# Layer-0 expert-row accumulation split between TensorE and VectorE for the first two tiles, with its slot and semaphore counts

A Trainium2 kernel in raw Bass, reviewed for correctness before it was run.

## The reference

~~~python
import jax, jax.numpy as jnp
from jax import lax
import numpy as np
D_MODEL = 1024
BATCH = 1
SEQ = 512
DEPTH = 2
DEC_BATCH = 8
DEC_SEQ = 1
PAST_LEN = 1024
PAGE_SIZE = 128
N_EVEN = (DEPTH + 1) // 2
N_ODD = DEPTH // 2
D_CONV = D_MODEL // 2
CONV_W = 3
N_HEADS_B = 8
HEAD_DIM_B = (D_MODEL // 2) // N_HEADS_B
D_ATT = N_HEADS_B * HEAD_DIM_B
DILATED_PAIRS = ((128, 1), (512, 4), (2048, 16))
WINDOW_MAX = max(w for w, _ in DILATED_PAIRS)
ATT_BLOCK = 128
NEG_INF = -1e30
POOL_WINDOWS = (2, 4, 8, 16)
POOL_GROUP = D_MODEL // len(POOL_WINDOWS)
POOL_STATE = max(POOL_WINDOWS) - 1
PEER_HEADS = 8
PEER_QDIM = 256
PEER_HALF = PEER_QDIM // 2
N_KEYS = 128
N_EXPERTS = N_KEYS * N_KEYS
PEER_TOPK = 16
PEER_CHUNK = 256
NORM_EPS = 1e-6
kernel_name = 'hybrid_conv_dilated_pool_peer_step'
def rms_norm(x, g):
    x32 = x.astype(jnp.float32)
    r = lax.rsqrt(jnp.mean(x32 * x32, axis=-1, keepdims=True) + NORM_EPS)
    return (x32 * r).astype(x.dtype) * g
def split_projection(h, w_in):
    p = h @ w_in
    cuts = [D_CONV, 2 * D_CONV, 3 * D_CONV, 3 * D_CONV + D_ATT, 3 * D_CONV + 2 * D_ATT]
    return jnp.split(p, cuts, axis=-1)
def gated_short_conv(gate_b, u_hist, conv_w):
    T = gate_b.shape[1]
    y = conv_w[0] * u_hist[:, 0:T]
    for i in range(1, CONV_W):
        y = y + conv_w[i] * u_hist[:, i:i + T]
    return gate_b * y
def to_heads(t):
    return t.reshape(t.shape[0], t.shape[1], N_HEADS_B, HEAD_DIM_B)
def dilated_branch_prompt(q, k, v, window, dil):
    b, S, H, hd = q.shape
    n_back = window // dil
    L = S // dil
    nb = -(-L // ATT_BLOCK)
    pad_end = nb * ATT_BLOCK - L
    def residues(t):
        return t.reshape(b, L, dil, H, hd).transpose(0, 2, 1, 3, 4).reshape(b * dil, L, H, hd)
    qb = jnp.pad(residues(q), ((0, 0), (0, pad_end), (0, 0), (0, 0))).reshape(b * dil, nb, ATT_BLOCK, H, hd)
    def band(t):
        tb = jnp.pad(residues(t), ((0, 0), (ATT_BLOCK, pad_end), (0, 0), (0, 0)))
        tb = tb.reshape(b * dil, nb + 1, ATT_BLOCK, H, hd)
        return jnp.concatenate([tb[:, :-1], tb[:, 1:]], axis=2)
    kb, vb = band(k), band(v)
    s = jnp.einsum('bnqhd,bnkhd->bnhqk', qb, kb)
    qi = jnp.arange(ATT_BLOCK)[:, None]
    ki = jnp.arange(2 * ATT_BLOCK)[None, :]
    dist = qi + ATT_BLOCK - ki
    key_pos = (jnp.arange(nb) * ATT_BLOCK - ATT_BLOCK)[:, None, None] + ki[None]
    mask = ((dist >= 0) & (dist <= n_back))[None] & (key_pos >= 0)
    s = jnp.where(mask[None, :, None], s, NEG_INF)
    m = jnp.max(s, axis=-1, keepdims=True)
    p = jnp.exp(s - m)
    den = jnp.sum(p, axis=-1)
    o = jnp.einsum('bnhqk,bnkhd->bnqhd', p, vb) / den.transpose(0, 1, 3, 2)[..., None]
    lse = (m[..., 0] + jnp.log(den)).transpose(0, 1, 3, 2)
    o = o.reshape(b * dil, nb * ATT_BLOCK, H, hd)[:, :L]
    lse = lse.reshape(b * dil, nb * ATT_BLOCK, H)[:, :L]
    o = o.reshape(b, dil, L, H, hd).transpose(0, 2, 1, 3, 4).reshape(b, S, H, hd)
    lse = lse.reshape(b, dil, L, H).transpose(0, 2, 1, 3).reshape(b, S, H)
    return o, lse
def dilated_branch_sample(q, k_all, v_all, window, dil, wb):
    T = q.shape[1]
    n_back = window // dil
    idx = wb + jnp.arange(T)[:, None] - jnp.arange(n_back + 1)[None, :] * dil
    valid = idx >= 0
    idx = jnp.maximum(idx, 0)
    kg = k_all[:, idx]
    vg = v_all[:, idx]
    s = jnp.einsum('bthd,btjhd->bhtj', q, kg)
    s = jnp.where(valid[None, None], s, NEG_INF)
    m = jnp.max(s, axis=-1, keepdims=True)
    p = jnp.exp(s - m)
    den = jnp.sum(p, axis=-1)
    o = jnp.einsum('bhtj,btjhd->bthd', p, vg) / den.transpose(0, 2, 1)[..., None]
    lse = (m[..., 0] + jnp.log(den)).transpose(0, 2, 1)
    return o, lse
def combine_branches(branches):
    o = jnp.stack([br[0] for br in branches])
    lse = jnp.stack([br[1] for br in branches])
    wts = jax.nn.softmax(lse, axis=0)
    return jnp.sum(wts[..., None] * o, axis=0)
def even_mixer_prompt(h, w_in, conv_w, w_out):
    b, S, _ = h.shape
    gate_b, gate_c, xv, q, k, v = split_projection(h, w_in)
    u_hist = jnp.pad(gate_c * xv, ((0, 0), (CONV_W - 1, 0), (0, 0)))
    y_a = gated_short_conv(gate_b, u_hist, conv_w)
    q, k, v = to_heads(q), to_heads(k), to_heads(v)
    qf = q.astype(jnp.float32) * HEAD_DIM_B ** -0.5
    kf, vf = k.astype(jnp.float32), v.astype(jnp.float32)
    y_b = combine_branches([dilated_branch_prompt(qf, kf, vf, w, d) for w, d in DILATED_PAIRS])
    y_b = y_b.reshape(b, S, D_ATT).astype(h.dtype)
    out = jnp.concatenate([y_a, y_b], axis=-1) @ w_out
    wb = min(WINDOW_MAX, S)
    return out, u_hist[:, -(CONV_W - 1):], k[:, S - wb:], v[:, S - wb:]
def even_mixer_sample(h, conv_state, k_state, v_state, w_in, conv_w, w_out):
    b, T, _ = h.shape
    gate_b, gate_c, xv, q, k, v = split_projection(h, w_in)
    u_hist = jnp.concatenate([conv_state.astype(h.dtype), gate_c * xv], axis=1)
    y_a = gated_short_conv(gate_b, u_hist, conv_w)
    q, k, v = to_heads(q), to_heads(k), to_heads(v)
    wb = k_state.shape[1]
    k_all = jnp.concatenate([k_state.astype(h.dtype), k], axis=1)
    v_all = jnp.concatenate([v_state.astype(h.dtype), v], axis=1)
    qf = q.astype(jnp.float32) * HEAD_DIM_B ** -0.5
    kf, vf = k_all.astype(jnp.float32), v_all.astype(jnp.float32)
    y_b = combine_branches([dilated_branch_sample(qf, kf, vf, w, d, wb) for w, d in DILATED_PAIRS])
    y_b = y_b.reshape(b, T, D_ATT).astype(h.dtype)
    out = jnp.concatenate([y_a, y_b], axis=-1) @ w_out
    return out, u_hist[:, -(CONV_W - 1):], k_all[:, -wb:], v_all[:, -wb:]
def pool_mix(u, pool_w, pool_b, pool_scale, n_out):
    b, L, _ = u.shape
    u32 = u.astype(jnp.float32)
    csum = jnp.concatenate([jnp.zeros_like(u32[:, :1]), jnp.cumsum(u32, axis=1)], axis=1)
    rows = jnp.arange(1, L + 1, dtype=jnp.float32)
    groups = []
    for g, w in enumerate(POOL_WINDOWS):
        c = csum[:, :, g * POOL_GROUP:(g + 1) * POOL_GROUP]
        lagged = jnp.pad(c[:, :L + 1 - w], ((0, 0), (w - 1, 0), (0, 0)))
        mean = (c[:, 1:] - lagged) / jnp.minimum(rows, w)[None, :, None]
        groups.append(mean - u32[:, :, g * POOL_GROUP:(g + 1) * POOL_GROUP])
    y = jnp.stack(groups, axis=2)[:, L - n_out:].astype(u.dtype)
    y = jnp.einsum('btgc,gcd->btgd', y, pool_w) + pool_b
    return y.reshape(b, n_out, D_MODEL) * pool_scale
def peer_ffn(h, wq, subkeys, u_tab, v_tab):
    b, T, D = h.shape
    n = b * T
    chunk = min(PEER_CHUNK, n)
    n_chunks = -(-n // chunk)
    hc = jnp.pad(h.reshape(n, D), ((0, n_chunks * chunk - n), (0, 0))).reshape(n_chunks, chunk, D)
    sk = subkeys.astype(jnp.float32)
    def retrieve(hb):
        q = (hb @ wq).astype(jnp.float32).reshape(chunk, PEER_HEADS, 2, PEER_HALF)
        s = jnp.einsum('nhcd,hckd->nhck', q, sk)
        sv, si = lax.top_k(s, PEER_TOPK)
        cand = (sv[:, :, 0, :, None] + sv[:, :, 1, None, :]).reshape(chunk, PEER_HEADS, PEER_TOPK * PEER_TOPK)
        cs, ci = lax.top_k(cand, PEER_TOPK)
        i1 = jnp.take_along_axis(si[:, :, 0], ci // PEER_TOPK, axis=-1)
        i2 = jnp.take_along_axis(si[:, :, 1], ci % PEER_TOPK, axis=-1)
        expert = i1 * N_KEYS + i2
        g = jax.nn.softmax(cs, axis=-1)
        act = jax.nn.gelu(jnp.einsum('nd,nhkd->nhk', hb, u_tab[expert]).astype(jnp.float32), approximate=False)
        return jnp.einsum('nhk,nhkd->nd', (g * act).astype(hb.dtype), v_tab[expert])
    out = lax.map(retrieve, hc)
    return out.reshape(n_chunks * chunk, D)[:n].reshape(b, T, D)
def setup_inputs(seed: int = 0) -> dict:
    key = jax.random.key(seed)
    ks = jax.random.split(key, 20)
    f32 = jnp.float32
    wb = min(WINDOW_MAX, PAST_LEN)
    def nrm(k, shape, scale):
        return jax.random.normal(k, shape, f32) * scale
    return {
        'x_prompt': nrm(ks[0], (BATCH, SEQ, D_MODEL), 1.0),
        'x_sample': nrm(ks[1], (DEC_BATCH, DEC_SEQ, D_MODEL), 1.0),
        'state_conv': nrm(ks[2], (N_EVEN, DEC_BATCH, CONV_W - 1, D_CONV), 1.0),
        'state_win_k': nrm(ks[3], (N_EVEN, DEC_BATCH, wb, N_HEADS_B, HEAD_DIM_B), 1.0),
        'state_win_v': nrm(ks[4], (N_EVEN, DEC_BATCH, wb, N_HEADS_B, HEAD_DIM_B), 1.0),
        'state_pool': nrm(ks[5], (N_ODD, DEC_BATCH, POOL_STATE, D_MODEL), 1.0),
        'norm_mix': 1.0 + nrm(ks[6], (DEPTH, D_MODEL), 0.1),
        'w_in_ab': nrm(ks[7], (N_EVEN, D_MODEL, 3 * D_CONV + 3 * D_ATT), D_MODEL ** -0.5),
        'conv_w': nrm(ks[8], (N_EVEN, CONV_W, D_CONV), 0.5),
        'w_out_ab': nrm(ks[9], (N_EVEN, D_CONV + D_ATT, D_MODEL), (D_CONV + D_ATT) ** -0.5),
        'pool_w': nrm(ks[10], (N_ODD, len(POOL_WINDOWS), POOL_GROUP, POOL_GROUP), POOL_GROUP ** -0.5),
        'pool_b': nrm(ks[11], (N_ODD, len(POOL_WINDOWS), POOL_GROUP), 0.01),
        'pool_scale': 1.0 + nrm(ks[12], (N_ODD, D_MODEL), 0.1),
        'norm_ffn': 1.0 + nrm(ks[13], (DEPTH, D_MODEL), 0.1),
        'peer_wq': nrm(ks[14], (DEPTH, D_MODEL, PEER_HEADS * PEER_QDIM), D_MODEL ** -0.5),
        'peer_subkeys': nrm(ks[15], (DEPTH, PEER_HEADS, 2, N_KEYS, PEER_HALF), PEER_HALF ** -0.5),
        'peer_u': nrm(ks[16], (DEPTH, N_EXPERTS, D_MODEL), D_MODEL ** -0.5),
        'peer_v': nrm(ks[17], (DEPTH, N_EXPERTS, D_MODEL), 0.2),
        'norm_final': 1.0 + nrm(ks[18], (D_MODEL,), 0.1),
    }
def reference(x_prompt, x_sample, state_conv, state_win_k, state_win_v, state_pool,
              norm_mix, w_in_ab, conv_w, w_out_ab, pool_w, pool_b, pool_scale,
              norm_ffn, peer_wq, peer_subkeys, peer_u, peer_v, norm_final):
    xp, xs = x_prompt, x_sample
    conv_p, conv_s, wk_p, wk_s, wv_p, wv_s, pool_p, pool_s = [], [], [], [], [], [], [], []
    for l in range(DEPTH):
        hp = rms_norm(xp, norm_mix[l])
        hs = rms_norm(xs, norm_mix[l])
        if l % 2 == 0:
            e = l // 2
            op, cp, kp, vp = even_mixer_prompt(hp, w_in_ab[e], conv_w[e], w_out_ab[e])
            osm, cs, ksm, vsm = even_mixer_sample(hs, state_conv[e], state_win_k[e], state_win_v[e],
                                                  w_in_ab[e], conv_w[e], w_out_ab[e])
            conv_p.append(cp); conv_s.append(cs)
            wk_p.append(kp); wk_s.append(ksm)
            wv_p.append(vp); wv_s.append(vsm)
        else:
            o = l // 2
            op = pool_mix(hp, pool_w[o], pool_b[o], pool_scale[o], hp.shape[1])
            pool_p.append(hp[:, -POOL_STATE:])
            hcat = jnp.concatenate([state_pool[o].astype(hs.dtype), hs], axis=1)
            osm = pool_mix(hcat, pool_w[o], pool_b[o], pool_scale[o], hs.shape[1])
            pool_s.append(hcat[:, -POOL_STATE:])
        xp = xp + op
        xs = xs + osm
        xp = xp + peer_ffn(rms_norm(xp, norm_ffn[l]), peer_wq[l], peer_subkeys[l], peer_u[l], peer_v[l])
        xs = xs + peer_ffn(rms_norm(xs, norm_ffn[l]), peer_wq[l], peer_subkeys[l], peer_u[l], peer_v[l])
    y_prompt = rms_norm(xp, norm_final)
    y_sample = rms_norm(xs, norm_final)
    return (y_prompt, y_sample, jnp.stack(conv_p), jnp.stack(conv_s), jnp.stack(wk_p), jnp.stack(wk_s),
            jnp.stack(wv_p), jnp.stack(wv_s), jnp.stack(pool_p), jnp.stack(pool_s))
_drawn_inputs = setup_inputs
def setup_inputs(seed=0):
    import zlib
    import numpy as np
    out = dict(_drawn_inputs(seed))
    spreads = {}
    factors = {'pool_b': 6.141}
    for name, (base, spread) in spreads.items():
        noise = np.random.default_rng([zlib.crc32(name.encode()), seed]).standard_normal(out[name].shape)
        drawn = base * np.exp(spread * noise) if base else spread * noise
        out[name] = __import__('jax').numpy.asarray(drawn.astype(out[name].dtype))
    for name, factor in factors.items():
        out[name] = (out[name] * factor).astype(out[name].dtype)
    return out
~~~

## The kernel before

This version passed the check below.

Parts that the change does not touch are left out, as marked.

~~~python
import concourse.bass as bass
from concourse import mybir
from concourse.alu_op_type import AluOpType as ALU
from contextlib import ExitStack
import math
f32 = mybir.dt.float32
u32 = mybir.dt.uint32
i32 = mybir.dt.int32
ACT = mybir.ActivationFunctionType
AX = mybir.AxisListType
P = 128
D = 1024
KD = D // P
SEQ = 512
T = SEQ // P
B = 8
L = 2
NH = 8
HD = 64
DA = NH * HD
CA = DA // P
PAST = 1024
PH = 8
HC = 2 * PH
NK = 128
NE = NK * NK
TOP = 16
EPS = 1e-6
NEG = -1e30
LOWEST = -3.0e38
POOL_W = (2, 4, 8, 16)
NG = len(POOL_W)
GW = D // NG
PS = max(POOL_W) - 1
WC = P
NW = 3
BT = T // 2
BN = BT * P
HT_N = BN + B
NB = 5
ACC_BANK = 6
ROW_BANK = 4
U_SLOTS = 5
V_SLOTS = 8
DIAGS = 4
SETS = 4
PAIRS = TOP // 2
LOW = PH * B
SAMPLE_ROWS = 65
LOC = (P, P, SAMPLE_ROWS)
TASKS = T * PH + 1
NORMS = ((1, 2, 0), (1, 2, 0), (3, 4), (3, 4), (1, 2), (1, 2), (3, 4, 0), (3, 4, 0), (1,), (2,), (3,), (4,), (0,))
FINAL = 8
def has_sample(l, b):
    return (l, b) in ((0, 0), (1, 1))
def pieces(l, b):
    out = []
    e = 4 * l + 2 * b
    def norm(e):
        out.extend([(("squares", e), 2), (("normed", e), 2)])
    def transposed(e):
        for j in range(BT):
            for half in range(2):
                out.append((("hT", e, j, half), 1))
        if has_sample(l, b):
            out.append((("hT", e, "s", 0), 1))
    norm(e)
    if (l, b) == (0, 0):
# ... lines 69 to 81 left out
        for m in range(BT * NH + 1):
            out.append((("attend", b, m), 0.9))
            out.append((("exp", b, m + 1), 0.9))
            if m < 8:
                out.append((gated[m], 2.8))
            elif 8 < m < 13:
                out.append((gated[m - 1], 2.8))
            out.append((("count", b, m + 1), 0.9))
            if m < 8:
                out.append((("qrep", m), 1))
            elif m == 8:
                out.append((("tails", b), 1))
                out.append((("weights",), 1))
# ... lines 95 to 99 left out
        for half in range(2):
            for j in range(BT):
                out.append((("wt", b, j, half), 1))
            if b == 0:
                out.append((("wt", b, "s", half), 1))
    elif l == 0:
        transposed(e)
        for kind in "qk":
# ... lines 108 to 154 left out
EARLY = 4
# ... lines 156 to 159 left out
AHEAD = TOP // 2
HALF = TOP // 2
def searched_at(task):
    return (task - 1) * TOP - AHEAD
def agenda():
# ... lines 165 to 178 left out
    for at, todo in found.items():
        for piece in todo:
            if piece[0] == "sc":
                l, b, hc = piece[1:]
                assert at + TOP + 1 < searched_at(l * TASKS + b * BT * PH + hc // 2), piece
    return found
AGENDA = agenda()
def closing():
    found = {}
    for t in range(T - 1):
        found[TASKS + (t + 1) * PH, 6] = [("squares", FINAL + t)]
        found[TASKS + (t + 1) * PH, 10] = [("normed", FINAL + t)]
    found[L * TASKS - 1, 8] = [("squares", FINAL + T - 1)]
    return found
CLOSING = closing()
def is_sample(tau):
    return tau % TASKS == T * PH
def steps(tau):
    return PAIRS if is_sample(tau) else TOP
def first(tau):
    return tau * TOP - tau // TASKS * (TOP - PAIRS)
def places(tau, k):
    n = TOP // steps(tau)
    return range(k * n, (k + 1) * n)
def jobs_of(piece):
    kind = piece[0]
    if kind in ("hT", "p", "v", "kn", "wo", "wt", "skT", "pp", "pps", "pl", "q", "sc"):
        return [piece]
    if kind == "small":
        return [("conv_state",), ("conv_w",)]
    if kind == "own":
        return [("kns",), ("qns",)]
    if kind == "tails":
        return [("us",)] if piece[1] == 0 else [("utail",)]
    if kind == "attend":
        b, m = piece[1:]
        out = []
        if m + 1 < BT * NH:
            out.append(("s", b, m + 1))
        if 0 <= m < BT * NH:
            out.append(("pT", b, m))
        if m >= 1 and (m - 1) % NH == NH - 1:
            out.append(("yT", b, (m - 1) // NH))
        return out
# ... lines 223 to 241 left out
def build(nc, x_prompt, x_sample, state_conv, state_win_k, state_win_v, state_pool, norm_mix, w_in_ab,
# ... lines 243 to 245 left out
    JOBS = psum_jobs()
    ctx = ExitStack()
    with ctx:
        def sb(name, shape, dt=f32):
            return ctx.enter_context(nc.sbuf_tensor(name, shape, dt))
        def sem(name):
            return ctx.enter_context(nc.semaphore(name))
        X = sb("X", [P, T + 1, D])
        H = sb("H", [P, (T + 1) * D])
        Hv = H[:, :].rearrange("p (s d) -> p s d", d=D)
        HT = sb("HT", [P, KD, HT_N])
        SC = sb("SC", [P, T * HC * NK + 2 * NK])
        RING = sb("RING", [P, (U_SLOTS + V_SLOTS) * D])
        WCH = sb("WCH", [P, NW, KD, WC])
        KT = sb("KT", [P, CA, SEQ])
        VN = sb("VN", [P, T, DA])
        YT = sb("YT", [P, KD, HT_N])
        SKT = sb("SKT", [P, HC, NK])
        G = sb("G", [P, D])
        hrep = sb("hrep", [P, D])
        ident = sb("ident", [P, P])
        COUNT = sb("COUNT", [P, T, P])
        MASKED = sb("MASKED", [P, T, P])
        POOL_CUR = sb("POOL_CUR", [P, NG, P])
        POOL_PREV = sb("POOL_PREV", [P, NG, P])
        POOL_FIRST = sb("POOL_FIRST", [P, NG, P])
        POOL_STATE_M = sb("POOL_STATE_M", [P, NG, B])
        POOL_NEW_M = sb("POOL_NEW_M", [P, NG, B])
# ... lines 274 to 288 left out
        W = sb("W", [P, 4 * 2 * NK])
# ... lines 290 to 311 left out
        KV = 3 * DA
# ... lines 313 to 327 left out
        UW = BN + 2
# ... lines 329 to 333 left out
        Y = SC[:, o:o + 2 * DA].rearrange("p (a n) -> p a n", a=2)
        S = H[:, 3 * D:4 * D].rearrange("p (a n) -> p a n", a=2)
        PT = H[:, 4 * D:5 * D].rearrange("p (a n) -> p a n", a=2)
# ... lines 337 to 355 left out
        POOL_STEPS = 8 + 5 * NG
# ... lines 357 to 359 left out
        SP_ = SC[:, o:o + 2 * P + SAMPLE_ROWS]
        o += 2 * P + SAMPLE_ROWS
        SPT = SC[:, o:o + 3 * B * NH].rearrange("p (t n) -> p t n", t=3)
        assert o + 3 * B * NH <= T * HC * NK
        CHUNKS = chunk_list()
        PSUM = ctx.enter_context(nc.psum_tensor("PSUM", [P, 8, 512], f32))
        row = PSUM[:, ROW_BANK:ROW_BANK + 2, :].rearrange("p a n -> p (a n)")
        bank_full = [sem(f"bank_full{b}") for b in range(NB)]
        bank_emptied = [sem(f"bank_emptied{b}") for b in range(NB)]
# ... lines 369 to 387 left out
        dve_chain = sem("dve_chain")
        squares_ready = sem("squares_ready")
        root_ready = sem("root_ready")
        rows_normed = sem("rows_normed")
        kv_cleared = sem("kv_cleared")
        max_ready = sem("max_ready")
        exp_ready = sem("exp_ready")
        probs_ready = sem("probs_ready")
        y_done = sem("y_done")
        y_normed = sem("y_normed")
        k_scored = sem("k_scored")
        sy_done = sem("sy_done")
        sy_moved = sem("sy_moved")
        sprobs_ready = sem("sprobs_ready")
        smax_ready = sem("smax_ready")
        sexp_ready = sem("sexp_ready")
        u_landed = [sem(f"u_landed{s}") for s in range(U_SLOTS)]
        v_landed = [sem(f"v_landed{s}") for s in range(V_SLOTS)]
        prev_saved = sem("prev_saved")
        u_freed = sem("u_freed")
        v_freed = sem("v_freed")
        idx_ready = sem("idx_ready")
        cs_ready = sem("cs_ready")
        gates_exp = sem("gates_exp")
        gelu_done = sem("gelu_done")
        gate_ready = sem("gate_ready")
        diag_ready = sem("diag_ready")
        acc_added = sem("acc_added")
        def bank(name):
            return PSUM[:, JOBS[name][0], :]
        def wait_full(eng, name):
            b, use = JOBS[name]
            eng.wait_ge(bank_full[b], use + 1)
        def emptied(ins, name):
            ins.then_inc(bank_emptied[JOBS[name][0]], 1)
        def wait_emptied(eng, name):
            b, use = JOBS[name]
            eng.wait_ge(bank_emptied[b], use + 1)
        def task(l, i, h):
            return l * TASKS + i * PH + h
        def sample_task(l):
            return l * TASKS + T * PH
        def unit(l, n):
            return l * (T + 1) + n
# ... lines 432 to 439 left out
        def _(sp):
# ... lines 441 to 444 left out
            def load_chunk(n):
                piece = CHUNKS[n]
                if piece[0] == "p":
                    src = w_in_ab[0, "bcxqk".index(piece[2]) * CA + piece[3]]
                elif piece[0] == "v":
                    src = w_in_ab[0, 5 * CA + piece[2]]
                elif piece[0] == "wo":
                    src = w_out_ab[0, piece[2]]
                else:
# ... lines 454 to 563 left out
        def _(pool):
            made = [0]
            def step(ins):
                made[0] += 1
                ins.then_inc(pool_consts, 1)
                pool.wait_ge(pool_consts, made[0])
            def keep(ap, base, cm, pattern, fill=0.0, op=ALU.is_ge):
                step(nc.gpsimd.affine_select(out=ap, in_=ap, compare_op=op, fill=fill, base=base,
# ... lines 572 to 592 left out
            n = 0
            for src, out in ((state_win_k, win_k_sample), (state_win_v, win_v_sample)):
                for b in range(B):
                    wait_full(pool, pace[n])
                    if n >= 2:
                        pool.wait_ge(cache_copied[n % 2], 16 * (n // 2))
                    pool.dma_start(out[0, b, 0:PAST - 1, :].rearrange("r n -> (r n)").rearrange("(a n) -> a n", a=P),
                                   src[0, b, 1:PAST, :].rearrange("r n -> (r n)").rearrange("(a n) -> a n", a=P)
                                   ).then_inc(cache_copied[n % 2], 16)
                    n += 1
            def gather(rows, slots, table, landed, tau, k):
                use = first(tau) + k
                at = pidx[:, k:k + 1] if is_sample(tau) else idx[:, tau % SETS, k:k + 1]
                pool.indirect_dma_start(
                    rows[:, use % slots, :], None, table.rearrange("l e d -> (l e) d"),
                    bass.IndirectOffsetOnAxis(ap=at, axis=0),
                ).then_inc(landed[use % slots], 16)
            def gather_u(tau, k):
                pool.wait_ge(u_freed, first(tau) + k + 1)
                gather(u_rows, U_SLOTS, peer_u, u_landed, tau, k)
            def gather_v(tau, k):
                if k % 2 == 0:
                    pool.wait_ge(v_freed, first(tau) + k + 2)
                gather(v_rows, V_SLOTS, peer_v, v_landed, tau, k)
            pool.wait_ge(idx_ready, 1)
            for k in range(TOP):
                gather_u(0, k)
            for tau in range(L * TASKS):
                follows = tau + 1 < L * TASKS
                if follows:
                    pool.wait_ge(idx_ready, tau + 2)
                for place in range(TOP):
                    if follows and place in [places(tau + 1, k)[0] for k in range(steps(tau + 1))]:
                        gather_u(tau + 1, place * steps(tau + 1) // TOP)
                    if place in [places(tau, k)[-1] for k in range(steps(tau))]:
                        gather_v(tau, place * steps(tau) // TOP)
        @block.tensor
        def _(pe):
            opened = []
            def open_bank(name):
                b, use = JOBS[name]
                assert use == sum(JOBS[other][0] == b for other in opened), name
                opened.append(name)
                if use:
                    pe.wait_ge(bank_emptied[b], use)
                return PSUM[:, b, :]
            def close_bank(ins, name):
                ins.then_inc(bank_full[JOBS[name][0]], 1)
            def transposes(name, width, pieces):
                out = open_bank(name)
                for n, src in enumerate(pieces):
                    rows, cols = src.shape
                    last = nc.tensor.transpose(out[0:cols, n * width:n * width + rows], src, ident[0:rows, 0:rows])
                close_bank(last, name)
            def chunks(row, n=4):
                return [row[:, c * P:(c + 1) * P] for c in range(n)]
            def wait_rows(l, b, e):
                for j in range(BT):
# ... lines 651 to 654 left out
            def across(piece, width, rows=HT):
                w = wait_chunk(pe, piece)
                out = open_bank(piece)
                for k in range(KD):
                    last = nc.tensor.matmul(out[:, 0:width], w[:, k, :], rows[:, k, 0:width],
                                            start=(k == 0), stop=(k == KD - 1))
                close_bank(last, piece)
            def along(piece, rows, tiles, sample):
                w = wait_chunk(pe, piece)
                out = open_bank(piece)
                for j in range(tiles + sample):
                    m = P if j < tiles else B
                    for k in range(KD):
                        last = nc.tensor.matmul(out[0:m, j * P:(j + 1) * P], rows[:, k, j * P:j * P + m], w[:, k, :],
                                                start=(k == 0), stop=(k == KD - 1))
                close_bank(last, piece)
            def scores(b, m):
# ... lines 672 to 674 left out
                out = open_bank(("s", b, m))
                close_bank(nc.tensor.matmul(out[:, 0:(t + 1) * P], qT[lo:lo + HD, h // 2, j * P:(j + 1) * P],
                                            KT[lo:lo + HD, h // 2, 0:(t + 1) * P], start=True, stop=True), ("s", b, m))
            def weighted(b, m):
# ... lines 679 to 775 left out
            def front(piece):
# ... lines 777 to 857 left out
                    pooled_sample()
                if kind == "pl":
                    pool_mapped(*piece[1:])
                if kind == "q":
                    l, b, hc = piece[1:]
                    if hc == 0:
                        wait_rows(l, b, 4 * l + 2 * b + 1)
                        for j in range(4):
                            wait_emptied(pe, ("skT", l, j))
                    across(piece, HT_N if has_sample(l, b) else BN)
                if kind == "sc":
                    l, b, hc = piece[1:]
                    wait_emptied(pe, ("q", l, b, hc))
                    out = open_bank(piece)
                    for j in range(BT + has_sample(l, b)):
                        m = P if j < BT else B
                        last = nc.tensor.matmul(out[0:m, j * P:(j + 1) * P], qp[:, hc % 2, j * P:j * P + m],
                                                SKT[:, hc, :], start=True, stop=True)
                    close_bank(last, piece)
            def accumulate(k, tau, n, out_n, opens, closes, bank0=ACC_BANK):
                use = first(tau) + k
                pe.wait_ge(v_landed[use % V_SLOTS], 16 * (use // V_SLOTS + 1))
                pe.wait_ge(diag_ready, use + 1)
                for half in range(2):
                    last = nc.tensor.matmul(PSUM[0:out_n, bank0 + half, :], diag[0:n, k % DIAGS, 0:out_n],
                                            v_rows[0:n, use % V_SLOTS, half * 512:(half + 1) * 512],
                                            start=opens and k == 0, stop=closes and k == steps(tau) - 1,
                                            skip_group_check=True)
                last.then_inc(v_freed, 1)
            def tile_unit(l, i):
                if unit(l, i):
                    pe.wait_ge(acc_added, unit(l, i))
                for h in range(PH):
                    for k in range(TOP):
                        accumulate(k, task(l, i, h), P, P, h == 0, h == PH - 1)
                        for piece in AGENDA.get(task(l, i, h) * TOP + k, ()):
                            front(piece)
            pe.wait_ge(consts, 2)
            for piece in opening()[0]:
                front(piece)
            pe.sem_inc(v_freed, V_SLOTS)
            for n in range(-TOP, 0):
                for piece in AGENDA.get(n, ()):
                    front(piece)
            for l in range(L):
                for i in range(T):
                    tile_unit(l, i)
                if l == 0:
# ... lines 906 to 916 left out
        def _(act):
            def copy_out(name, out, src, scale=1.0):
                wait_full(act, name)
                emptied(nc.scalar.activation(out, src, ACT.Copy, scale=scale), name)
            def wide(name, n=4, width=P):
                return bank(name)[:, 0:n * width].rearrange("p (c n) -> p c n", c=n)
            def two_tiles(piece, n=P):
                return bank(piece)[:, 0:BT * n].rearrange("p (t n) -> p t n", t=BT)
            def attend(b, m):
                n = BT * NH
                if m >= 1:
                    w = (b * BT + (m - 1) // NH + 1) * P
                    if m >= 3:
                        act.wait_ge(y_done, b * n + m - 2)
                    copy_out(("pT", b, m - 1), PT[:, (m - 1) % 2, 0:w], bank(("pT", b, m - 1))[:, 0:w])
                if (m >= 2 and (m - 2) % NH == NH - 1) or m == n:
                    j = (m - 2) // NH
                    copy_out(("yT", b, j), YT[:, CA:2 * CA, j * P:(j + 1) * P], wide(("yT", b, j)))
            def exponentials(b, m):
                w = (b * BT + m // NH + 1) * P
                act.wait_ge(max_ready, b * BT * NH + m + 1)
                nc.scalar.activation(S[:, m % 2, 0:w], S[:, m % 2, 0:w], ACT.Exp,
                                     bias=negm[:, m % 2:m % 2 + 1]).then_inc(exp_ready, 1)
            def front(piece):
                kind = piece[0]
                if kind == "squares":
                    act.wait_ge(squares_ready, piece[1] + 1)
                    nc.scalar.activation(rstd[:], ss[:], ACT.Sqrt).then_inc(root_ready, 1)
                if kind == "hT":
# ... lines 946 to 950 left out
                if kind == "skT":
                    copy_out(piece, SKT[:, 4 * piece[2]:4 * piece[2] + 4, :], wide(piece))
                if kind == "p" and piece[2] in "cqk":
                    b, k, c = piece[1:]
                    big, small, scale = {"c": (uT[:, c, 2:UW], c_s, 1.0), "q": (qT[:, c, :], qT_s, HD ** -0.5),
                                         "k": (KT[:, c, b * BN:(b + 1) * BN], kT_s, 1.0)}[k]
                    wait_full(act, piece)
                    last = nc.scalar.activation(big, bank(piece)[:, 0:BN], ACT.Copy, scale=scale)
                    if b == 0:
                        last = nc.scalar.activation(small[:, c, :], bank(piece)[:, BN:HT_N], ACT.Copy, scale=scale)
                    emptied(last, piece)
                if kind == "v":
                    b, c = piece[1:]
                    cols = slice(c * P, (c + 1) * P)
                    wait_full(act, piece)
                    last = nc.scalar.activation(VN[:, b * BT:(b + 1) * BT, cols], two_tiles(piece), ACT.Copy)
                    if b == 0:
                        last = nc.scalar.activation(v_s[0:B, cols], bank(piece)[0:B, BN:BN + P], ACT.Copy)
                    emptied(last, piece)
                if kind == "wo":
# ... lines 971 to 982 left out
                if kind == "attend":
                    attend(*piece[1:])
                if kind == "exp" and piece[2] < BT * NH:
                    exponentials(*piece[1:])
                if kind == "weights":
                    act.wait_ge(smax_ready, 1)
                    nc.scalar.activation(SP_[0:B * NH, :], bank(("ssT",))[0:B * NH, 0:2 * P + SAMPLE_ROWS], ACT.Exp,
                                         bias=snegm[0:B * NH, 0:1]).then_inc(sexp_ready, 1)
# ... lines 991 to 993 left out
                if kind == "pps":
                    copy_out(piece, pT_s[:, :, :], wide(piece, KD, B))
                if kind == "q":
                    l, b, hc = piece[1:]
                    if hc >= 2:
                        wait_full(act, ("sc", l, b, hc - 2))
                    w = HT_N if has_sample(l, b) else BN
                    copy_out(piece, qp[:, hc % 2, 0:w], bank(piece)[:, 0:w])
            def gates(par, tau):
                act.wait_ge(cs_ready, tau + 1)
                nc.scalar.activation(ex[:, par, :], cs[:, par, :], ACT.Exp, bias=ncs[:, par:par + 1],
                                     accum_out=exsum[:, par:par + 1]).then_inc(gates_exp, 1)
            def activate(tau, half):
                n = steps(tau) // 2
                part = slice(half * n, (half + 1) * n)
                act.wait_ge(u_freed, first(tau) + (half + 1) * n + U_SLOTS)
                nc.scalar.activation(act_h[:, tau % SETS, part], dots[:, tau % SETS, part], ACT.Gelu).then_inc(gelu_done, 1)
            def diagonal(tau, k):
                if 2 * k % steps(tau) == 0:
                    act.wait_ge(gate_ready, 2 * tau + 2 * k // steps(tau) + 1)
                selector, n = (sel_b[:], B) if is_sample(tau) else (ident[:], P)
                act.wait_ge(v_freed, first(tau) + k + 1 + V_SLOTS - DIAGS)
                nc.scalar.activation(diag[:, k % DIAGS, 0:n], selector, ACT.Copy,
                                     scale=gate[:, tau % SETS, k:k + 1]).then_inc(diag_ready, 1)
            def between(tau, place):
                if place == 1:
                    activate(tau, 1)
                    if tau + 1 < L * TASKS:
                        gates((tau + 1) % SETS, tau + 1)
                for piece in CLOSING.get((tau, place), ()):
                    front(piece)
                if place == 9 and tau + 1 < L * TASKS:
                    activate(tau + 1, 0)
                if tau or place:
                    for piece in AGENDA.get(tau * TOP + place - 1, ()):
                        front(piece)
            for piece in opening()[0]:
                front(piece)
            gates(0, 0)
            for n in range(-TOP, 0):
                for piece in AGENDA.get(n, ()):
                    front(piece)
            activate(0, 0)
            for tau in range(L * TASKS):
                for k in range(steps(tau)):
                    diagonal(tau, k)
                    for place in places(tau, k):
# ... lines 1041 to 1043 left out
        def _(dve):
# ... lines 1045 to 1049 left out
            V = nc.vector
            def squares(e):
                for s in NORMS[e]:
                    n = P if s else B
                    chain["n"] += 1
                    V.tensor_tensor_reduce(out=Hv[0:n, s, :], in0=X[0:n, s, :], in1=X[0:n, s, :], scale=1.0,
                                           scalar=0.0, op0=ALU.mult, op1=ALU.add,
                                           accum_out=ss[0:n, s:s + 1]).then_inc(dve_chain, 1)
                dve.wait_ge(dve_chain, chain["n"])
                V.tensor_scalar(ss[:], ss[:], 1.0 / D, EPS, ALU.mult, ALU.add).then_inc(squares_ready, 1)
            def normed_rows(e):
                dve.wait_ge(root_ready, e + 1)
                step(V.reciprocal(rstd[:], rstd[:]))
                dve.wait_ge(g_loaded, 16 * (min(e, FINAL) + 1))
                for s in NORMS[e]:
                    n = P if s else B
# ... lines 1066 to 1104 left out
            def sample_placed(l):
                for n in range(2):
                    dve.wait_ge(sample_moved[n], 16 * PH * (l + 1))
            def conv_consts():
                wait_full(dve, ("conv_state",))
# ... lines 1110 to 1164 left out
            def counted(b, m):
# ... lines 1166 to 1169 left out
                V.tensor_tensor_reduce(out=S[:, m % 2, 0:n], in0=S[:, m % 2, 0:n],
                                       in1=COUNT[:, T - 1 - t:T, :].rearrange("p a b -> p (a b)"), scale=1.0, scalar=0.0,
                                       op0=ALU.mult, op1=ALU.add, accum_out=den[:, t % 2, h:h + 1]).then_inc(probs_ready, 1)
            def attention_normed(t):
                dve.wait_ge(probs_ready, (t + 1) * NH)
# ... lines 1175 to 1185 left out
            def sample_scored(b):
# ... lines 1187 to 1193 left out
                V.tensor_reduce(S_all[:, :, b, :], prod.rearrange("p (t h d) -> p t h d", t=3, h=NH), AX.X,
                                ALU.add).then_inc(k_scored, 1)
            def sample_weights():
                R = B * NH
                NS = 2 * P + SAMPLE_ROWS
# ... lines 1199 to 1220 left out
            def sample_gathered():
                dve.wait_ge(sy_done, B)
                V.tensor_copy(YT[:, CA:2 * CA, BN:HT_N],
                              PSUM[:, 6, 0:CA * B].rearrange("p (c b) -> p c b", c=CA)).then_inc(sy_moved, 1)
            def projected(b, j, half):
                piece = ("wt", b, j, half)
# ... lines 1227 to 1244 left out
            def key_scores(l, b, hc):
# ... lines 1246 to 1250 left out
                if has_sample(l, b):
                    if h >= 2 or l:
                        dve.wait_ge(sample_moved[h % 2], 32 * (PH // 2 * l + h // 2))
                    last = V.tensor_copy(sc_s[0:B, h % 2, hc % 2, :], bank(piece)[0:B, BN:BN + NK])
                emptied(last, piece)
# ... lines 1256 to 1297 left out
            def search(part, src, st, offset, paired):
# ... lines 1299 to 1305 left out
                if part == 2:
                    step(V.max(sv[:, 0, 8:16], scw[:, 0, :]))
                    step(V.max_index(si[:, 0, 8:16], sv[:, 0, 8:16], scw[:, 0, :]))
                if part == 3:
                    step(V.max(sv[:, 1, 0:8], sc[:, 1, :]))
                    step(V.max_index(si[:, 1, 0:8], sv[:, 1, 0:8], sc[:, 1, :]))
                if part == 4:
                    step(V.match_replace(scw[:, 1, :], sv[:, 1, 0:8], sc[:, 1, :], LOWEST))
                    step(V.max(sv[:, 1, 8:16], scw[:, 1, :]))
                if part == 5:
                    step(V.max_index(si[:, 1, 8:16], sv[:, 1, 8:16], scw[:, 1, :]))
                    step(V.tensor_tensor(sums, sv[:, 0, :].unsqueeze(2).to_broadcast([P, TOP, TOP]),
                                         sv[:, 1, :].unsqueeze(1).to_broadcast([P, TOP, TOP]), ALU.add))
                if part == 6:
                    step(V.max(cs[:, st, 0:8], cand))
                    step(V.max_index(ci[:, 0:8], cs[:, st, 0:8], cand))
                if part == 7:
                    step(V.match_replace(candw, cs[:, st, 0:8], cand, LOWEST))
                    step(V.max(cs[:, st, 8:16], candw))
                if part == 8:
                    V.tensor_scalar(ncs[:, st:st + 1], cs[:, st, 0:1], -1.0, None, ALU.mult).then_inc(cs_ready, 1)
# ... lines 1327 to 1337 left out
                if part == 12:
                    step(V.tensor_reduce(picked[:], onehot[:], AX.X, ALU.add))
                    step(V.tensor_scalar(picked[:, 0, :], picked[:, 0, :], float(NK), float(offset), ALU.mult, ALU.add))
                if part == 13 and paired:
                    V.tensor_tensor(pidx[0:LOW, :], pairs(picked[:, 0, :], True), pairs(picked[:, 1, :], True), ALU.add)
                    V.tensor_tensor(pidx[LOW:P, :], pairs(picked[:, 0, :], False), pairs(picked[:, 1, :], False),
                                    ALU.add).then_inc(idx_ready, 1)
                elif part == 13:
                    V.tensor_tensor(idx[:, st, :], picked[:, 0, :], picked[:, 1, :], ALU.add).then_inc(idx_ready, 1)
            def product(tau, row, k):
                round_, s = divmod(first(tau) + k, U_SLOTS)
                dve.wait_ge(u_landed[s], 16 * (round_ + 1))
                V.tensor_tensor_reduce(out=u_rows[:, s, :], in0=u_rows[:, s, :], in1=row, scale=1.0, scalar=0.0,
                                       op0=ALU.mult, op1=ALU.add,
                                       accum_out=dots[:, tau % SETS, k:k + 1]).then_inc(u_freed, 1)
            def pairs(ap, low):
                return ap.rearrange("p (j two) -> p j two", two=2)[0:LOW, :, 0] if low else \
                    ap.rearrange("p (j two) -> p j two", two=2)[LOW:P, :, 1]
            def weigh(tau, half):
                st, n = tau % SETS, steps(tau) // 2
                part = slice(half * n, (half + 1) * n)
                if half == 0:
                    dve.wait_ge(gates_exp, tau + 1)
                    step(V.reciprocal(rsum[:, tau % 2:tau % 2 + 1], exsum[:, st:st + 1]))
                    if is_sample(tau):
                        V.tensor_copy(pex[0:LOW, :], pairs(ex[:, st, :], True))
                        step(V.tensor_copy(pex[LOW:P, :], pairs(ex[:, st, :], False)))
                weights = pex[:, part] if is_sample(tau) else ex[:, st, part]
                dve.wait_ge(gelu_done, 2 * tau + half + 1)
                V.scalar_tensor_tensor(out=gate[:, st, part], in0=weights, scalar=rsum[:, tau % 2:tau % 2 + 1],
                                       in1=act_h[:, st, part], op0=ALU.mult, op1=ALU.mult).then_inc(gate_ready, 1)
            Xf = X[:, :, :].rearrange("p s d -> p (s d)")
            def add_unit(tau, at, n=P, bank0=ACC_BANK):
                dve.wait_ge(v_freed, V_SLOTS + first(tau))
                for half in range(2):
                    rows = Xf[0:n, at + half * 512:at + half * 512 + 512]
                    last = V.tensor_tensor(rows, PSUM[0:n, bank0 + half, :], rows, ALU.add)
                last.then_inc(acc_added, 1)
            NT = 2 * NK
            def search_step(at):
                n, part = divmod(at, TOP)
                l, place = divmod(n, TASKS)
                if n >= L * TASKS:
                    return
                if part == 0:
                    if place == T * PH:
                        sample_placed(l)
                    elif place % (BT * PH) < PH:
                        h = place % PH
                        wait_emptied(dve, ("sc", l, place // (BT * PH), 2 * h))
                        wait_emptied(dve, ("sc", l, place // (BT * PH), 2 * h + 1))
                search(part, SC[:, place * NT:(place + 1) * NT], n % SETS, l * NE, place == T * PH)
            def between(tau, k):
                if k == 2 and tau:
                    weigh(tau - 1, 1)
                if k == 10:
                    weigh(tau, 0)
                search_step((tau + 1) * TOP + k + AHEAD)
                for piece in AGENDA.get((tau - 1) * TOP + k - 1, ()):
                    front(piece)
                for piece in CLOSING.get((tau - 1, k), ()):
                    front(piece)
            def tile_unit(l, i):
                source = Hv[:, i + 1, :]
                if l or i >= BT:
                    wait_emptied(dve, [name for name in JOBS if JOBS[name][0] == ROW_BANK][-1])
                    dve.wait_ge(u_freed, first(task(l, i, 0)) + U_SLOTS)
                    step(V.tensor_copy(row, source))
                    source = row
                for h in range(PH):
                    tau = task(l, i, h)
                    for k in range(TOP):
                        product(tau, source, k)
                        between(tau, k)
                    if h == 0 and i:
                        add_unit(tau, i * D)
                    elif h == 0 and l:
                        add_unit(tau, 0, B)
            dve.wait_ge(x_loaded, 16 * (BT + 1))
            for piece in opening()[0]:
                front(piece)
                if piece == ("sc", 0, 0, 1):
# ... lines 1420 to 1422 left out
                    dve.sem_inc(u_freed, U_SLOTS)
                if piece[0:3] == ("sc", 0, 0) and piece[3] >= 1:
                    for at in range(6 * (piece[3] - 1), 6 * piece[3] if piece[3] + 1 < EARLY else TOP):
                        search_step(at)
            for at in range(TOP, TOP + AHEAD):
                search_step(at)
            for l in range(L):
                for i in range(T):
                    tile_unit(l, i)
                tau = sample_task(l)
                dve.wait_ge(hrep_moved, 32 * PH * (l + 1))
                dve.wait_ge(u_freed, first(tau) + U_SLOTS)
                step(V.tensor_copy(row, hrep[:]))
                for k in range(PAIRS):
                    product(tau, row, k)
                    for place in places(tau, k):
                        between(tau, place)
# ... lines 1440 to 1449 left out
_INS = ["x_prompt", "x_sample", "state_conv", "state_win_k", "state_win_v", "state_pool", "norm_mix", "w_in_ab",
        "conv_w", "w_out_ab", "pool_w", "pool_b", "pool_scale", "norm_ffn", "peer_wq", "peer_subkeys", "peer_u",
        "peer_v", "norm_final"]
_OUTS = [("y_prompt", (1, SEQ, D)), ("y_sample", (B, 1, D)), ("conv_prompt", (1, 1, 2, DA)),
# ... lines 1454 to 1456 left out
def kernel(**inputs):
# ... lines 1458 to 1462 left out
    for name in _INS:
# ... lines 1464 to 1473 left out
        args.append(nc.dram_tensor(f"in_{name}", a.shape, mybir.dt.from_np(a.dtype), kind="ExternalInput").ap())
    for name, shape in _OUTS:
        args.append(nc.dram_tensor(f"out_{name}", shape, f32, kind="ExternalOutput").ap())
# ... lines 1477 to 1485 left out
~~~

## The change

For the sixteen tasks of the first two prompt tiles in layer 0, every fourth gathered `peer_v` row is taken off TensorE. VectorE adds it straight into the residual `X` with one multiply-add scaled by its gate, and the other rows still go through diagonal matmuls into PSUM. `pe_rows` and `vector_rows` split the running row count, so the diagonal ring, the slot recycling on the Pool queue and the unit's evacuation each count only the rows of their own engine. A new semaphore `v_added` reports the VectorE rows.

~~~diff
--- before.py
+++ after.py
@@ -43,8 +43,9 @@
 U_SLOTS = 5
 V_SLOTS = 8
 DIAGS = 4
 SETS = 4
+SHARE = 4
 PAIRS = TOP // 2
 LOW = PH * B
 SAMPLE_ROWS = 65
 LOC = (P, P, SAMPLE_ROWS)
@@ -196,8 +197,14 @@
 def steps(tau):
     return PAIRS if is_sample(tau) else TOP
 def first(tau):
     return tau * TOP - tau // TASKS * (TOP - PAIRS)
+def by_vector(tau, k):
+    return tau < BT * PH and k % SHARE == SHARE - 1
+def pe_rows(use):
+    return use - min(use, BT * PH * TOP) // SHARE
+def vector_rows(use):
+    return use - pe_rows(use)
 def places(tau, k):
     n = TOP // steps(tau)
     return range(k * n, (k + 1) * n)
 def jobs_of(piece):
@@ -405,8 +412,9 @@
         v_landed = [sem(f"v_landed{s}") for s in range(V_SLOTS)]
         prev_saved = sem("prev_saved")
         u_freed = sem("u_freed")
         v_freed = sem("v_freed")
+        v_added = sem("v_added")
         idx_ready = sem("idx_ready")
         cs_ready = sem("cs_ready")
         gates_exp = sem("gates_exp")
         gelu_done = sem("gelu_done")
@@ -610,10 +618,17 @@
             def gather_u(tau, k):
                 pool.wait_ge(u_freed, first(tau) + k + 1)
                 gather(u_rows, U_SLOTS, peer_u, u_landed, tau, k)
             def gather_v(tau, k):
-                if k % 2 == 0:
-                    pool.wait_ge(v_freed, first(tau) + k + 2)
+                use = first(tau) + k
+                if use < V_SLOTS:
+                    pool.wait_ge(v_freed, V_SLOTS)
+                elif use - V_SLOTS < BT * PH * TOP:
+                    pool.wait_ge(v_freed, V_SLOTS + pe_rows(use - V_SLOTS + 1))
+                    if k % SHARE == SHARE - 1:
+                        pool.wait_ge(v_added, vector_rows(use - V_SLOTS + 1))
+                elif k % 2 == 0:
+                    pool.wait_ge(v_freed, V_SLOTS + pe_rows(use - V_SLOTS + 2))
                 gather(v_rows, V_SLOTS, peer_v, v_landed, tau, k)
             pool.wait_ge(idx_ready, 1)
             for k in range(TOP):
                 gather_u(0, k)
@@ -875,14 +890,17 @@
                                                 SKT[:, hc, :], start=True, stop=True)
                     close_bank(last, piece)
             def accumulate(k, tau, n, out_n, opens, closes, bank0=ACC_BANK):
                 use = first(tau) + k
+                if by_vector(tau, k):
+                    return
+                last_row = max(n for n in range(steps(tau)) if not by_vector(tau, n))
                 pe.wait_ge(v_landed[use % V_SLOTS], 16 * (use // V_SLOTS + 1))
-                pe.wait_ge(diag_ready, use + 1)
+                pe.wait_ge(diag_ready, pe_rows(use) + 1)
                 for half in range(2):
-                    last = nc.tensor.matmul(PSUM[0:out_n, bank0 + half, :], diag[0:n, k % DIAGS, 0:out_n],
+                    last = nc.tensor.matmul(PSUM[0:out_n, bank0 + half, :], diag[0:n, pe_rows(use) % DIAGS, 0:out_n],
                                             v_rows[0:n, use % V_SLOTS, half * 512:(half + 1) * 512],
-                                            start=opens and k == 0, stop=closes and k == steps(tau) - 1,
+                                            start=opens and k == 0, stop=closes and k == last_row,
                                             skip_group_check=True)
                 last.then_inc(v_freed, 1)
             def tile_unit(l, i):
                 if unit(l, i):
@@ -1011,10 +1029,13 @@
             def diagonal(tau, k):
                 if 2 * k % steps(tau) == 0:
                     act.wait_ge(gate_ready, 2 * tau + 2 * k // steps(tau) + 1)
                 selector, n = (sel_b[:], B) if is_sample(tau) else (ident[:], P)
-                act.wait_ge(v_freed, first(tau) + k + 1 + V_SLOTS - DIAGS)
-                nc.scalar.activation(diag[:, k % DIAGS, 0:n], selector, ACT.Copy,
+                if by_vector(tau, k):
+                    return
+                row = pe_rows(first(tau) + k)
+                act.wait_ge(v_freed, row + 1 + V_SLOTS - DIAGS)
+                nc.scalar.activation(diag[:, row % DIAGS, 0:n], selector, ACT.Copy,
                                      scale=gate[:, tau % SETS, k:k + 1]).then_inc(diag_ready, 1)
             def between(tau, place):
                 if place == 1:
                     activate(tau, 1)
@@ -1367,9 +1388,10 @@
                 V.scalar_tensor_tensor(out=gate[:, st, part], in0=weights, scalar=rsum[:, tau % 2:tau % 2 + 1],
                                        in1=act_h[:, st, part], op0=ALU.mult, op1=ALU.mult).then_inc(gate_ready, 1)
             Xf = X[:, :, :].rearrange("p s d -> p (s d)")
             def add_unit(tau, at, n=P, bank0=ACC_BANK):
-                dve.wait_ge(v_freed, V_SLOTS + first(tau))
+                dve.wait_ge(v_freed, V_SLOTS + pe_rows(first(tau)))
+                dve.wait_ge(v_added, vector_rows(first(tau)))
                 for half in range(2):
                     rows = Xf[0:n, at + half * 512:at + half * 512 + 512]
                     last = V.tensor_tensor(rows, PSUM[0:n, bank0 + half, :], rows, ALU.add)
                 last.then_inc(acc_added, 1)
@@ -1386,11 +1408,24 @@
                         h = place % PH
                         wait_emptied(dve, ("sc", l, place // (BT * PH), 2 * h))
                         wait_emptied(dve, ("sc", l, place // (BT * PH), 2 * h + 1))
                 search(part, SC[:, place * NT:(place + 1) * NT], n % SETS, l * NE, place == T * PH)
+            def add_row(tau, k):
+                use = first(tau) + k
+                slot = use % V_SLOTS
+                x = X[:, tau // PH + 1, :]
+                dve.wait_ge(v_landed[slot], 16 * (use // V_SLOTS + 1))
+                dve.wait_ge(gate_ready, 2 * tau + 2 * k // TOP + 1)
+                dve.wait_ge(v_added, vector_rows(use))
+                V.scalar_tensor_tensor(out=x, in0=v_rows[:, slot, :], scalar=gate[:, tau % SETS, k:k + 1], in1=x,
+                                       op0=ALU.mult, op1=ALU.add).then_inc(v_added, 1)
             def between(tau, k):
                 if k == 2 and tau:
                     weigh(tau - 1, 1)
+                if k and tau and by_vector(tau - 1, k - 1):
+                    add_row(tau - 1, k - 1)
+                if k == 0 and tau >= 2 and by_vector(tau - 2, TOP - 1):
+                    add_row(tau - 2, TOP - 1)
                 if k == 10:
                     weigh(tau, 0)
                 search_step((tau + 1) * TOP + k + AHEAD)
                 for piece in AGENDA.get((tau - 1) * TOP + k - 1, ()):
~~~

## The check

The check is the build for the chip, then a run in the instruction-level simulator with its race detector on. The run must end, and the outputs must be finite and agree with the reference within bounds. The ways it can end:

A. it passes
B. a data race: two accesses to the same memory (SBUF, PSUM or DRAM) that nothing orders, a PSUM bank conflict among them
C. a semaphore race: a wait that different increments can meet, or an increment or clear that is not ordered with a wait and can change what the wait sees
D. deadlock or hang: instructions wait on each other for ever, whether the build finds the cycle, the simulator stops, or the run times out
E. NaN or inf turns up in an output or on the way
F. wrong values: finite, but they differ from the reference by more than the check allows
G. a read of memory that was never written or still holds another tile's data, or an access out of bounds
H. the build refuses the kernel: no space, an operand or instruction that the hardware rules do not allow, or a check of the builder such as low-precision accumulation
I. the chip stops the program with an error

## The review, before the run

**Row counts.** `by_vector` holds for tau < 16 and k = 3, 7, 11, 15. `first(tau)` is a multiple of 16 there, so `use - min(use, 256) // 4` counts exactly the TensorE rows before `use`. After row 256 the offset stays at 64. This is consistent.

**diag ring.** ScalarE writes `diag[:, row % DIAGS]` and TensorE reads `pe_rows(use) % DIAGS`, so both use one index. TensorE waits for `diag_ready` at `pe_rows(use) + 1`. ScalarE waits for `v_freed` at `row + 1 + V_SLOTS - DIAGS`, which means TensorE row `row - 4` has finished. Safe.

**V slots.** For rows 8 to 263, Pool waits for `V_SLOTS + pe_rows(use - 7)`. When k % 4 == 3 it also waits for `v_added` at `vector_rows(use - 7)`. Row 11 reuses slot 3 and waits for `v_added` >= 1, which is row 3. From row 264 the paired wait returns: k = 8 of task 16 waits for 8 + pe_rows(258) = 202. Safe.

**PSUM group.** `start` falls on k = 0, always a TensorE row. `stop` falls on k = 14 through `last_row`. Safe.

**add_row operands.** The row is guarded by `v_landed`, the gate by `gate_ready` (1 for k < 8, 2 after), and the read-modify-write of `X` by `v_added` at `vector_rows(use)`. Calls run in rising `use`, so that last wait is always met. The gate set is rewritten four tasks later, after its last read at tau + 2. All operands start at partition 0. `tau // PH + 1` is the right `X` slot.

**Order against gathers.** Pool issues `gather_v(tau-1, k-1)` before `gather_u(tau, k)`, and `product(tau, k)` has already waited for the latter. Rows 3, 7 and 11 therefore add no new cycle. Row 15 is held back to place 0 of tau + 2, behind `gather_u(tau+2, 0)`, which is also sound for the gathers.

**Evacuation of a unit (least trust).** `add_unit` now has `dve.wait_ge(v_added, vector_rows(first(tau)))`. `tile_unit` calls it under `if h == 0 and i:`, after the sixteen places of the new tile's first task and before the next task begins.

The first such call is l = 0, i = 1, tau = 8. There `first(8)` = 128, `pe_rows` = 96 and `vector_rows` = 32, so VectorE waits for `v_added` >= 32.

The increments VectorE has issued by then are:
- Tasks 0 to 6, rows 3, 7, 11: at places 4, 8, 12 of tasks 1 to 7, giving 21.
- Tasks 0 to 6, row 15: at place 0 of tasks 2 to 8, giving 7. The last comes from `between(8, 0)`, which adds row (6, 15).
- Task 7, rows 3, 7, 11: at places 4, 8, 12 of task 8, giving 3.

The total is 31. The missing row is (7, 15). The line `if k == 0 and tau >= 2 and by_vector(tau - 2, TOP - 1):` issues it in `between(9, 0)`, which comes after `add_unit(8, D)` in the same in-order VectorE stream. No other engine increments `v_added`, so VectorE waits for an instruction behind its own wait.

The stall spreads. TensorE stops in `tile_unit(0, 1)` on `acc_added` >= 1. Pool runs out of `u_freed` and `v_freed`, and ScalarE runs out of `v_freed`. The old `add_unit` waited only for TensorE rows, which did not depend on later VectorE work. The same shortfall would recur at task 16, with 63 against 64.

**Anything earlier.** From the first `add_row` up to this point `X` slot 1 is touched only by VectorE's chained adds, and the `v_added` and `v_freed` values used by Pool are all reachable. There is no sign of an earlier race or build refusal. The omitted lines could hold another `v_freed` wait, but they cannot supply the missing VectorE increment.

Chances: A 2, B 2, C 1, D 92, E 0, F 1, G 0, H 1, I 1.

Forecast: D.

## The result

The version deadlocked.

~~~text
DeadlockException: Deadlock detected!
simulate(): machine quiescent with 13 timeline(s) still parked — deadlock:
  core 0 I-10628: parked on SemWait { wait: SyncWait { sync_type: semaphore, id: 174, ant_name: Some("acc_added"), wait_mode: sem_ge_imm, wait_value: Some(1), wait_reg: None }, receive_overhead_ns: 12 }
  core 0 I-15993: parked on SemWait { wait: SyncWait { sync_type: semaphore, id: 140, ant_name: Some("max_ready"), wait_mode: sem_ge_imm, wait_value: Some(28), wait_reg: None }, receive_overhead_ns: 8 }
  core 0 I-15995: parked on DeviceAcquire { device: Engine { engine: Activation, component: WAIT_STAGE }, role: OTHER, parts: DeviceParts { mask: 65535, mode: 0 } }
  core 0 I-15997: parked on DeviceAcquire { device: Engine { engine: Activation, component: WAIT_STAGE }, role: OTHER, parts: DeviceParts { mask: 65535, mode: 0 } }
  core 0 I-15999: parked on DeviceAcquire { device: Engine { engine: Activation, component: WAIT_STAGE }, role: OTHER, parts: DeviceParts { mask: 65535, mode: 0 } }
  core 0 I-16001: parked on DeviceAcquire { device: Engine { engine: Activation, component: WAIT_STAGE }, role: OTHER, parts: DeviceParts { mask: 65535, mode: 0 } }
  core 0 I-1829: parked on SemWait { wait: SyncWait { sync_type: semaphore, id: 165, ant_name: Some("u_freed"), wait_mode: sem_ge_imm, wait_value: Some(150), wait_reg: None }, receive_overhead_ns: 8 }
  core 0 I-20203: parked on SemWait { wait: SyncWait { sync_type: semaphore, id: 167, ant_name: Some("v_added"), wait_mode: sem_ge_imm, wait_value: Some(32), wait_reg: None }, receive_overhead_ns: 7 }
  core 0 I-20204: parked on DeviceAcquire { device: Engine { engine: DVE, component: WAIT_STAGE }, role: OTHER, parts: DeviceParts { mask: 65535, mode: 0 } }
  core 0 I-20206: parked on DeviceAcquire { device: Engine { engine: DVE, component: WAIT_STAGE }, role: OTHER, parts: DeviceParts { mask: 65535, mode: 0 } }
  core 0 I-20209: parked on DeviceAcquire { device: Engine { engine: DVE, component: WAIT_STAGE }, role: OTHER, parts: DeviceParts { mask: 65535, mode: 0 } }
  core 0 I-26178: parked on DeviceAcquire { device: Engine { engine: DVE, component: WAIT_STAGE }, role: OTHER, parts: DeviceParts { mask: 65535, mode: 0 } }
  core 0 I-362: parked on SemWait { wait: SyncWait { sync_type: semaphore, id: 100, ant_name: Some("bank_full0"), wait_mode: sem_ge_imm, wait_value: Some(40), wait_reg: None }, receive_overhead_ns: 0 }
  Core 0: DVE waits for an instruction of its own.
[cut]
~~~

## The repair

A later version passed the same check. Against the failing version:

~~~diff
--- before.py
+++ after.py
@@ -1417,20 +1417,20 @@
                 dve.wait_ge(gate_ready, 2 * tau + 2 * k // TOP + 1)
                 dve.wait_ge(v_added, vector_rows(use))
                 V.scalar_tensor_tensor(out=x, in0=v_rows[:, slot, :], scalar=gate[:, tau % SETS, k:k + 1], in1=x,
                                        op0=ALU.mult, op1=ALU.add).then_inc(v_added, 1)
             def between(tau, k):
                 if k == 2 and tau:
                     weigh(tau - 1, 1)
                 if k and tau and by_vector(tau - 1, k - 1):
                     add_row(tau - 1, k - 1)
-                if k == 0 and tau >= 2 and by_vector(tau - 2, TOP - 1):
-                    add_row(tau - 2, TOP - 1)
+                if k == TOP - 1 and tau and by_vector(tau - 1, k):
+                    add_row(tau - 1, k)
                 if k == 10:
                     weigh(tau, 0)
                 search_step((tau + 1) * TOP + k + AHEAD)
                 for piece in AGENDA.get((tau - 1) * TOP + k - 1, ()):
                     front(piece)
                 for piece in CLOSING.get((tau - 1, k), ()):
                     front(piece)
             def tile_unit(l, i):
                 source = Hv[:, i + 1, :]
~~~

## Why

The change delays one row too far for the wait that counts it. `add_unit` gained `dve.wait_ge(v_added, vector_rows(first(tau)))`, which asks for every VectorE row before task tau. `between` issues row 15 of a task only under `if k == 0 and tau >= 2 and by_vector(tau - 2, TOP - 1):`, so the row runs at the first place two tasks later.

The first call is `add_unit(8, D)`. `tile_unit(0, 1)` makes it after the sixteen places of task 8 and before task 9. With `first(8)` = 128 the wait is 128 - 96 = 32.

VectorE has by then issued these increments of `v_added`:
- rows 3, 7 and 11 of tasks 0 to 7: 24;
- row 15 of tasks 0 to 6: 7.

That makes 31.

In VectorE's code order the waiter, `add_unit(8, D)`, comes first. The holder, `add_row(7, 15)` inside `between(9, 0)`, comes after it. The waiter therefore waits for an increment that cannot issue until the waiter has passed. The only increment of `v_added` in the change is in `add_row`, on VectorE.

The message fits.
- I-20203 is parked on `v_added` with `wait_value: Some(32)`, and the last line shown reads "DVE waits for an instruction of its own."
- `acc_added` at 1 is TensorE's `pe.wait_ge(acc_added, unit(l, i))` at `unit(0, 1)` = 1. It waits for the increment at the end of the stalled `add_unit`.
- `u_freed` at 150 is `gather_u(9, 5)`, since 144 + 5 + 1 = 150. VectorE has done nine tasks, or 144 products, and the seed is `U_SLOTS` = 5, so the count stands at 149.
- `max_ready` at 28 is, by the visible code, the ScalarE wait in `exponentials` with b = 1 and m = 11.

The repair replaces the two lines for row 15 with `if k == TOP - 1 and tau and by_vector(tau - 1, k):` and `add_row(tau - 1, k)`. Row 15 of task 7 now runs at place 15 of task 8, the last place before `add_unit(8, D)`. The count there is 8 × 4 = 32, and at task 16 it is 64.

The earlier slot does not close another cycle. `gather_v(7, 15)` on Pool needs `v_freed` >= 8 + `pe_rows(120)` = 98 and `v_added` >= `vector_rows(120)` = 30. The thirtieth VectorE row is (7, 7), issued at place 8 of task 8. The gate wait of 16 is met by `weigh(7, 1)` at place 2.

This cures the order and does not silence the check. The wait in `add_unit` stays, and every row is still added before the unit closes. Lowering the wait to 31 would leave row (7, 15) to change the same rows of `X` after the unit was reported as added (not run). The `pe_rows` indexing of `diag`, the Pool waits in `gather_v` and `last_row` are untouched by the repair and have nothing to do with the fault.

The message does not print the value of `v_added`, so 31 comes from the code. The increment of `max_ready` and the waiter on `bank_full0` at 40 lie in lines left out, so those two links are not traced here.

## On a chip

Yes, the kernel would hang, since nothing later on VectorE can run to supply the missing increment. The Trainium skill, "Debugging Trainium Hangs", lists an unsatisfiable set of semaphore waits among the causes of a hang, and "PSUM — Partial Sum Buffer" calls the VectorE queue strict FIFO. No chip run is shown.

## The review in hindsight

The review was right about the cause and the letter. The deciding step was to place `add_unit(8, D)` and `between(9, 0)` in the one VectorE stream and to count the increments issued before the wait: "The total is 31. The missing row is (7, 15)." The tool's `wait_value: Some(32)` and its line on DVE waiting for itself confirm that step.

One detail of the spread was off. The review said "ScalarE runs out of v_freed", but the wait the tool lists from the ScalarE code shown is `max_ready` at 28. The review had traced ScalarE only through `diagonal`, while `exponentials` also waits, through `act.wait_ge(max_ready, ...)`, for an increment that lies in lines left out. "Pool runs out of u_freed and v_freed" was half borne out: Pool is parked on `u_freed` at 150. Neither point touches the verdict.

## What to carry to other kernels

When work is deferred to a later trip of a software pipeline, list the deferred instructions in code order against every wait that counts them, above all where the waiting engine is the one that issues them. Count at the boundary, such as the wait that closes a tile, because a row held back one trip too far can go missing there. Moving the work earlier also needs its own inputs checked, as with the `gather_v(7, 15)` waits here.
